# A change to a kernel

A Trainium2 kernel in raw Bass. Each change is traced through the code before it is run; then its result is given, and at the end why.

## The inputs

From the reference program:

~~~python
D_MODEL = 1024
BATCH = 1
SEQ = 512
DEPTH = 1
CHUNK = 64
Q_BLOCK = 128
HEAD_DIM = 64
N_HEADS_SB = 8
N_HEADS_FOX = 8
D_SB = N_HEADS_SB * HEAD_DIM
D_FOX = N_HEADS_FOX * HEAD_DIM
N_BRANCH = 2
IN_SIZES = (D_SB, D_SB, D_SB, D_SB,
            D_FOX, D_FOX, D_FOX, D_FOX,
            N_HEADS_FOX,
            N_BRANCH * D_MODEL)
D_IN = sum(IN_SIZES)
EPS = 1e-6
NEG_BIG = -1e30
N_MEM = 256
MIX_WIDTH = D_MODEL
DA_WIDTH = MIX_WIDTH // 2
CV_WIDTH = MIX_WIDTH - DA_WIDTH
DA_HEADS = 4
DA_VDIM = DA_WIDTH // DA_HEADS
DA_QKDIM = DA_VDIM // 2
ROT_DIM = DA_QKDIM // 4
ROPE_THETA = 500000.0
CV_KERNEL = 31
X_HEADS = 4
X_HEAD_DIM = D_MODEL // X_HEADS
D_FF = 2816
FFN_KERNEL = 3
Q_COLS = DA_HEADS * 2 * DA_QKDIM
K_COLS = DA_HEADS * 2 * DA_QKDIM
V_COLS = DA_HEADS * DA_VDIM
CV_COLS = 2 * CV_WIDTH
IN_COLS = Q_COLS + K_COLS + V_COLS + CV_COLS
_drawn_inputs = setup_inputs
def setup_inputs(seed=0):
    out = dict(first_inputs(seed))
    for name, value in second_inputs(seed + 1).items():
        if name != "x":
            out[name + "_2"] = value
    return out
def setup_inputs(seed=0):
    import zlib
    import numpy as np
    out = dict(_drawn_inputs(seed))
    spreads = {}
    factors = {'norm_g': 5.564,
     'b_gate': 8.0,
     'norm_mix_g_2': 3.1,
     'lam_q1_2': 8.0,
     'lam_k1_2': 2.839,
     'subln_g_2': 5.929,
     'cv_dw_b_2': 3.525,
     'cv_ln_g_2': 6.006,
     'cv_ln_b_2': 6.723,
     'norm_cross_g_2': 8.0,
     'norm_mem_g_2': 8.0,
     'norm_ffn_g_2': 3.988,
     'norm_final_g_2': 2.855}
    for name, (base, spread) in spreads.items():
        noise = np.random.default_rng([zlib.crc32(name.encode()), seed]).standard_normal(out[name].shape)
        drawn = base * np.exp(spread * noise) if base else spread * noise
        out[name] = __import__('jax').numpy.asarray(drawn.astype(out[name].dtype))
    for name, factor in factors.items():
        out[name] = (out[name] * factor).astype(out[name].dtype)
    return out
~~~

## The kernel

This version passes the check below. Parts that the changes do not touch are left out, as marked.

~~~python
from contextlib import ExitStack
import numpy as np
import concourse.bass as bass
from concourse import mybir
F32 = mybir.dt.float32
F32R = mybir.dt.float32r
BF16 = mybir.dt.bfloat16
I32 = mybir.dt.int32
ALU = mybir.AluOpType
ACT = mybir.ActivationFunctionType
AX_X = mybir.AxisListType.X
P = 128
T = 512
# ... lines 14 to 17 left out
NEG = -1e30
# ... lines 19 to 31 left out
N_R = 6
NCON = len(CONSTS) * 128 + 16
def constants():
    i = np.arange(128)
    c = {
        "ident": np.eye(128),
        "tri8": np.where(i[:, None] >= i[None, :], -8.0, 0.0),
        "m8": np.full((128, 128), -8.0),
        "o1024": np.full((128, 128), 2.0 ** -10),
        "o128": np.full((128, 128), 2.0 ** -7),
        "o512": np.full((128, 128), 2.0 ** -9),
        "triu": np.where(i[:, None] <= i[None, :], 1.0, 0.0),
        "one": np.ones((128, 128)),
    }
    rot = np.zeros((128, 128))
    for g in (0, 64):
        for j in range(8):
            rot[g + 8 + j, g + j] = -1.0
            rot[g + j, g + 8 + j] = 1.0
    c["rot"] = rot
    out = np.zeros((128, NCON), np.float32)
    for n, name in enumerate(CONSTS):
        o = n * 128 + (16 if n >= N_R else 0)
        out[:, o:o + 128] = c[name]
# ... lines 56 to 64 stand in the diff
        out[g + 8:g + 16, o + 8] = inv
# ... lines 66 to 80 stand in the diff
    def up(self, *key):
        self.n += self.step
        if self.counting:
            assert key not in self.value, (self.name, key)
            self.value[key] = self.n
        else:
            assert self.value[key] == self.n, (self.name, key)
        return self.sem, self.step
    def at(self, key):
        return self.value[key]
class Nothing:
    def then_inc(self, sem, n):
        return self
class Engine:
    def __init__(self, e=None):
        self.e, self.passed, self.none = e, {}, Nothing()
    def wait_ge(self, signal, *key):
        if self.e is None:
            return
        n = signal.at(key)
        if self.passed.get(signal.name, 0) < n:
            self.passed[signal.name] = n
            self.e.wait_ge(signal.sem, n)
    def mm(self, out, lhs, rhs, start, stop, skip=False):
        return self.none if self.e is None else self.e.matmul(out, lhs, rhs, start=start, stop=stop,
                                                              skip_group_check=skip)
    def turn(self, out, in_, ident):
        return self.none if self.e is None else self.e.transpose(out, in_, ident)
    def fn(self, out, in_, func, **kw):
        return self.none if self.e is None else self.e.activation(out, in_, func, **kw)
# ... lines 111 to 118 left out
    def cp(self, out, in_):
        return self.none if self.e is None else self.e.tensor_copy(out, in_)
# ... lines 121 to 124 left out
    def zero(self, out):
        return self.none if self.e is None else self.e.memset(out, 0.0)
    def dma(self, out, in_):
        return self.none if self.e is None else self.e.dma_start(out, in_)
def f32(ap):
    return ap.bitcast(F32)
D_STEP = {0: (1, 3), 1: (1, 4), 2: (2, 0), 3: (2, 1), 4: (2, 3), 5: (2, 4), 6: (3, 0), 7: (3, 1), 8: (3, 3), 9: (3, 4)}
# ... lines 132 to 142 left out
def unit_order():
# ... lines 144 to 146 left out
    for c, br in ((1, "a"), (2, "a"), (3, "a"), (0, "b")):
# ... lines 148 to 159 left out
    for n in range(16):
        step = D_STEP.get(n, (0, 0))
        more = [("cw", 2 + x // 8, x // 2 % 4) for x in range(done, done + CW_HALVES[n]) if x % 2]
        done += CW_HALVES[n]
        u += [(("dq", "dk")[step[1] // 3], step[0])] if step[1] in (1, 4) else []
# ... lines 165 to 171 left out
    for g, (n0, n1) in enumerate(((0, 9), (9, 17), (17, 22))):
# ... lines 173 to 176 left out
PLACE = {u: j for j, u in enumerate(UNITS)}
# ... lines 178 to 182 left out
C2 = float(np.float32(np.round((2 * np.pi - C1) * 2 ** 20) / 2 ** 20))
C3 = float(2 * np.pi - C1 - C2)
MAGIC = 12582912.0
CO = N_R * 128
def build(nc, args):
# ... lines 188 to 190 left out
    off = [16512]
    def at(name, shape, dt, offset=None):
        nb = int(np.prod(shape[1:])) * (2 if dt == BF16 else 4)
        if offset is None:
            offset = off[0]
            off[0] += (nb + 31) // 32 * 32
        assert offset + nb <= 229344, (name, offset + nb)
        return nc.alloc_sbuf_tensor_at(name, list(shape), dt, offset=offset)
    RAW = [at(f"raw{i}", [P, U], F32) for i in range(RING)]
    WH = [at(f"wh{i}", [P, U], F32R) for i in range(RING)]
    WL = [at(f"wl{i}", [P, U], F32R) for i in range(RING)]
    h0 = off[0]
    HH = at("hh", [P, KC, T], F32R)
    HL = at("hl", [P, KC, T], F32R)
    KVT = at("kvt", [P, KC, T], F32, h0)
    MTh = at("mth", [P, KC, M], F32R, h0 + 16384)
    MTl = at("mtl", [P, KC, M], F32R, h0 + 24576)
# ... lines 208 to 214 stand in the diff
    nrm = at("nrm", [P, 96], F32)
    sq0 = off[0]
    GT = at("gt", [P, T], F32, sq0 + 2048)
    SQh = [at(f"sqh{i}", [P, T], F32R) for i in range(2)]
    SQl = [at(f"sql{i}", [P, T], F32R) for i in range(2)]
    GE = [at(f"ge{i}", [P, T], F32, sq0 + o) for i, o in enumerate((0, 4096, 6144))]
    base = off[0]
    X = at("x", [P, KC, T], F32)
    a1 = off[0]
    off[0] = base
    SPh = at("sph", [P, 1280], F32R)
    SPl = at("spl", [P, 1280], F32R)
    EWh = at("ewh", [P, 1280], F32R)
    EWl = at("ewl", [P, 1280], F32R)
    PTh = at("pth", [P, 4, T], F32R, base)
    PTl = at("ptl", [P, 4, T], F32R, base + 8192)
    VAh = at("vah", [P, 4, T], F32R)
    VAl = at("val", [P, 4, T], F32R)
    vb0 = off[0]
    VBh = at("vbh", [P, 4, T], F32R)
    VBl = at("vbl", [P, 4, T], F32R)
    MEMT = at("memt", [P, KC, M], F32, vb0)
# ... lines 237 to 243 stand in the diff
    MPh = at("mph", [P, M], F32R, yal0 + 4096)
    MPl = at("mpl", [P, M], F32R, yal0 + 5120)
# ... lines 246 to 260 stand in the diff
    RB = at("rb", [P, T], F32)
    b2 = off[0]
    CT = at("ct", [P, T], F32)
    STb = at("stb", [P, T], F32)
    cp0 = off[0]
    CPF = at("cpf", [P, 2, T + 30], F32)
    ac0 = off[0]
    off[0] += 4096
    cp1 = off[0]
    CPAh = at("cpah", [P, 2, T + 30], F32R)
    cp2 = off[0]
    CPAl = at("cpal", [P, 2, T + 30], F32R)
    o_ac, o_yc = (ac0, ac0 + 2048, cp1, cp1 + 2176), (cp0, cp0 + 2176, cp2, cp2 + 2176)
    AC = [at(f"ac{j}", [P, T], F32, o_ac[j]) for j in range(4)]
    LM = at("lm", [P, 384], F32, cp0 + 6912)
    v20 = off[0]
    V2h = at("v2h", [P, 4, T], F32R)
    V2l = at("v2l", [P, 4, T], F32R)
    dq0 = off[0]
# ... lines 280 to 283 left out
    yf0 = off[0]
# ... lines 285 to 294 left out
    off[0] = b2
# ... lines 296 to 299 left out
    off[0] = yf0
# ... lines 301 to 305 left out
    off[0] = b2
# ... lines 307 to 310 left out
    PS = [nc.alloc_psum_tensor(f"ps{i}", [P, T], F32) for i in range(8)]
    signals = []
    def sig(name, step=1):
        signals.append(Signal(name, step))
# ... lines 315 to 322 left out
    s_wh, s_wl, s_unit = sig("s_wh"), sig("s_wl"), sig("s_unit")
    s_sq, s_sqhd, s_sqld, s_sum = sig("s_sq"), sig("s_sqhd"), sig("s_sqld"), sig("s_sum")
    s_add, s_root, s_sqrt, s_spread = sig("s_add"), sig("s_root"), sig("s_sqrt"), sig("s_spread")
    s_conr, s_mk, s_mod, s_ada, s_modp, s_modc, s_gain = (
        sig(n) for n in ("s_conr", "s_mk", "s_mod", "s_ada", "s_modp", "s_modc", "s_gain"))
    s_ht, s_hh, s_hl = sig("s_ht"), sig("s_hh"), sig("s_hl")
    s_vh, s_vl, s_qh, s_ql, s_kh, s_kl, s_sz = (
        sig(n) for n in ("s_vh", "s_vl", "s_qh", "s_ql", "s_kh", "s_kl", "s_sz"))
    s_z, s_relu, s_abs, s_exp, s_ln, s_sp, s_sph, s_spl = (
        sig(n) for n in ("s_z", "s_relu", "s_abs", "s_exp", "s_ln", "s_sp", "s_sph", "s_spl"))
    s_cum, s_ew, s_ewh, s_ewl, s_pv, s_gy, s_yh, s_yl = (
        sig(n) for n in ("s_cum", "s_ew", "s_ewh", "s_ewl", "s_pv", "s_gy", "s_yh", "s_yl"))
    s_fz, s_fd, s_fa, s_fp = sig("s_fz"), sig("s_fd"), sig("s_fa"), sig("s_fp")
# ... lines 336 to 355 left out
    def con_r(name):
        o = CONSTS.index(name) * 128
        return conr[:, o:o + 128]
# ... lines 359 to 364 left out
    def ident(m):
        return con_f("ident").unsqueeze(1).to_broadcast([P, m, 128])
# ... lines 367 to 369 left out
    def tensor_program(pe):
        bank = [None] * 8
# ... lines 372 to 375 left out
        def chunks(name, b, ks, first, last, xh, xl, hs, ls, n=T):
# ... lines 377 to 380 left out
            for k in ks:
                w = slice(k * 128, k * 128 + 128)
# ... lines 383 to 404 left out
        def sums(key, b, ones, p, hs, ls, first, last, n=T):
            pe.wait_ge(hs, *key)
            pe.mm(PS[b][:, 0:n], con_r(ones), SQh[p][:, 0:n], first, False)
            pe.wait_ge(ls, *key)
            pe.mm(PS[b][:, 0:n], con_r(ones), SQl[p][:, 0:n], False, last).then_inc(*s_sum.up(*key))
        def columns(key, b, t, first=True, end=True):
            for n in range(4):
                last = pe.mm(PS[b][:, n:n + 1], t[:, 128 * n:128 * n + 128], con_f("one", 1), first and n == 0, end,
                             skip=True)
            last.then_inc(*s_sum.up(*key))
        def spread(norm, b, cols=None, of=None, m=4):
            take(b)
            pe.wait_ge(s_root, of or norm, "cols")
            cols = ncol(norm, m) if cols is None else cols
            for n in range(m):
# ... lines 420 to 429 stand in the diff
            for f in range(8):
                last = pe.mm(PS[b][:, f:f + 1], ma[:, f * 128:(f + 1) * 128], con_f("one", 1), True, True)
            last.then_inc(*s_modp.up(part))
            bank[b] = (s_modc, (part,))
        def ada_sums(part, b, ma):
            j = PLACE["ada", part, 7]
            pe.wait_ge(s_mod, part, 6)
            for f in range(4):
                pe.mm(PS[b][:, f:f + 1], ma[:, f * 128:(f + 1) * 128], con_f("one", 1), f == 0, False, skip=True)
            pe.wait_ge(l_raw[j % RING], j)
            for f in range(4):
                last = pe.mm(PS[b][:, f:f + 1], RAW[j % RING][:, f * 128:(f + 1) * 128], pcol("c", 7), False, True,
                             skip=True)
# ... lines 443 to 454 left out
        bank[7] = (s_sqrt, ("x",))
        spread("x", 7)
        bank[7] = (s_ht, ("1", 7))
        ada_sums(0, 1, MA2)
        def vproj(br, nm, gen, between=None):
# ... lines 460 to 470 left out
                        hl = HL[:, k, t * 128:(t + 1) * 128]
                        pe.wait_ge(s_hh, gen, k)
                        pe.mm(PS[2 + t][:, :], hh, WH[s][:, kk * T:(kk + 1) * T], k == 0, False)
                        pe.wait_ge(s_wl, (nm, u))
                        pe.mm(PS[2 + t][:, :], hh, WL[s][:, kk * T:(kk + 1) * T], False, False)
                        pe.wait_ge(s_hl, gen, k)
                        last = pe.mm(PS[2 + t][:, :], hl, WH[s][:, kk * T:(kk + 1) * T], False, k == KC - 1)
                    if u == 3 and t != v_rows(br)[3]:
                        last.then_inc(*s_pv.up(br, "v", t))
                last.then_inc(*s_unit.up((nm, u)))
            for t in range(4):
                bank[2 + t] = (s_vl, (br, t))
        def qkz(br, c, what, part):
# ... lines 484 to 490 stand in the diff
            if part:
                bank[b] = (s_gl, (n,))
        def beside_a(br, c, m, even):
            if even:
                qkz(br, c, "q", 0)
                qkz(br, c, "q", 1)
            else:
                qkz(br, c, "k", 1)
                qkz(br, c, "z", 0)
        def beside_b(br, c, m, even):
            if even:
                gate(2 * m, 0)
                gate(2 * m, 1)
                qkz(br, c, "k", 0)
            else:
                qkz(br, c, "z", 1)
# ... lines 507 to 525 stand in the diff
                b, n = 2 + i, T - 128 * i
                take(b)
                for j in range(3, i - 1, -1):
                    nj = T - 128 * j
                    o, w = PS[b][:, 128 * (j - i):n], con_r("tri8" if i == j else "m8")
                    pe.wait_ge(s_sph, h, j)
                    pe.mm(o, w, SPh[:, OFF[j]:OFF[j] + nj], False, False, skip=True)
                    pe.wait_ge(s_spl, h, j)
                    last = pe.mm(o, w, SPl[:, OFF[j]:OFF[j] + nj], False, j == i, skip=True)
                last.then_inc(*s_cum.up(h, i))
                bank[b] = (s_ew, (h, i))
        def pv_a(h):
            c, b = h // 2, 6 + h % 2
            take(b)
# ... lines 540 to 551 left out
        def forget(u):
# ... lines 553 to 555 left out
            if u == 2:
                pe.wait_ge(s_fd, "log")
# ... lines 558 to 560 left out
            if u == 3:
                pe.wait_ge(s_fd, "turned")
# ... lines 563 to 567 left out
                bank[1] = (s_fd, ("f",))
# ... lines 569 to 575 left out
        bank[6] = (s_root, ("mem", "mult"))
# ... lines 577 to 581 left out
        spread("mem", 6, m=2)
        bank[6] = (s_root, ("mem", "out"))
        qk_a(0)
        for h in range(8):
            br, c = z_step(h)
            if h == 0:
                beside_a(br, c, h // 2, h % 2 == 0)
            cum_a(h)
            if h:
                beside_a(br, c, h // 2, h % 2 == 0)
            if h < 7:
                qk_a(h + 1)
            pv_a(h)
# ... lines 595 to 615 stand in the diff
            for j in range(nj):
                last = pe.turn(PS[b][:, 128 * j:128 * j + 128], t[:, 128 * j:128 * j + 128], con_f("ident"))
            last.then_inc(*s_turn.up(*key))
            bank[b] = (s_ptl, key)
        def turn_b(h):
            for i in (3, 2, 1, 0):
                pe.wait_ge(s_pn, "b", h, i)
                turn(2 + i, i + 1, TM[3 - i], "b", h, i)
        def pv_b(h):
            c, b = h // 2, 6 + h % 2
            take(b)
            for i in (3, 2, 1, 0):
                pe.wait_ge(s_ptl, "b", h, i)
# ... lines 629 to 653 left out
        def oproj(name, br, b0, yh, yl):
            s = PLACE[name] % RING
            for g in range(2):
                take(b0 + g)
                pe.wait_ge(s_wh, name)
                for k in range(4):
                    w = slice(k * 256 + g * 128, k * 256 + g * 128 + 128)
# ... lines 661 to 678 left out
        def out_proj(nm, gen, banks, xh, xl, hs, ls, following, lead=0, end=None, both=False):
            def add(f):
# ... lines 681 to 683 left out
                for x, g in enumerate((gen, gen + "2")):
# ... lines 685 to 708 left out
        bank[6] = (s_root, ("m2", "col"))
        hproj("m", ("u", 4), 1)
        spread("m", 7, sm[:, 64:68], "m2")
        bank[7] = (s_root, ("m", "out"))
# ... lines 713 to 724 left out
        def dproj(h, step):
            b, nm = 0, ("dq", "dk")[step // 3]
            if step % 3 < 2:
                hhalf("m", (nm, h), step % 3, b)
# ... lines 729 to 734 left out
        def cw(j, q, part):
# ... lines 736 to 742 left out
            for x in TAPS[q][4 * part:4 * part + 4]:
                w = slice(128 * (x % 8), 128 * (x % 8) + 128)
# ... lines 745 to 749 left out
                last.then_inc(*s_unit.up(("cw", j, q)))
                if q == 3:
                    bank[1] = (s_ac, (j,))
        def qk_d(n):
            h, i = n // 4, n % 4
            p, m = h % 2, 128 * (i + 1)
            pe.wait_ge(s_dl, "dq", h)
            pe.wait_ge(s_dl, "dk", h)
            for c in range(2):
                b, r = 2 + 2 * (n % 2) + c, 64 * c
                qh, ql = (x[p][r:r + 64, 128 * i:128 * i + 128] for x in (DQh, DQl))
                kh, kl = (x[p][r:r + 64, 0:m] for x in (DKh, DKl))
                take(b)
# ... lines 763 to 769 stand in the diff
            turn(6, n % 4 + 1, TM[n % 3], "d", n)
        def pv_d(s):
            h, q, js = s // 2, s % 2, 2 * (s % 2) + 2
            take(7)
            pe.wait_ge(s_ptl, "d", 2 * s)
            pe.wait_ge(s_ptl, "d", 2 * s + 1)
            for j in range(js):
                o = max(0, 128 * j - 256 * q)
                vh, vl = (x[:, j, h * 128:(h + 1) * 128] for x in (V2h, V2l))
                pe.wait_ge(s_vl, "d", j)
                pe.mm(PS[7][:, o:256], vh, ATh[:, j, o:256], j == 0, False)
                pe.mm(PS[7][:, o:256], vh, ATl[:, j, o:256], False, False)
                last = pe.mm(PS[7][:, o:256], vl, ATh[:, j, o:256], False, j == js - 1)
# ... lines 783 to 793 left out
        def kv(p, x):
# ... lines 795 to 802 left out
            if p < 4:
                o = PS[1][:, M * x:M * x + M]
                for k in range(KC):
                    w = slice(128 * k, 128 * k + 128)
# ... lines 807 to 809 left out
            else:
                for m in range(2):
                    o, r = PS[1][:, M * m:M * m + M], slice(128 * m, 128 * m + 128)
                    for kk in range(4):
                        k, w = 4 * x + kk, slice(256 * kk, 256 * kk + 256)
# ... lines 815 to 854 left out
        for n in range(16):
            h, step = d_step(n)
            if n % 2 == 0:
# ... lines 858 to 867 left out
                if step is not None:
                    dproj(h, step)
                if n > KV_STEP:
                    kv(n - KV_STEP, 0)
            else:
                if step is not None:
                    dproj(h, step)
# ... lines 875 to 882 left out
            if step in (1, 4):
                dproj(h, step + 1)
# ... lines 885 to 907 left out
        bank[0] = (s_cqx, (0,))
# ... lines 909 to 914 left out
        bank[7] = (s_root, ("c", "out"))
        cq(2)
        def qk_c(h):
            p = h % 2
            for i in range(4):
# ... lines 920 to 929 left out
                last.then_inc(*s_z.up("c", h, i))
# ... lines 931 to 971 left out
        def up(f, b):
            hproj("f", ("up", f), b)
            bank[b] = (s_cb, (f,))
# ... lines 975 to 992 left out
        bank[0] = (s_cb, (0,))
# ... lines 994 to 996 left out
        bank[7] = (s_root, ("f", "out"))
        for g, (n0, n1) in enumerate(((0, 9), (9, 17), (17, 22))):
# ... lines 999 to 1002 left out
        bank[7] = (s_sqrt, ("o",))
# ... lines 1004 to 1012 left out
    def sb_pair(h, i):
        x, c0, n = {3: 0, 2: 2, 1: 0, 0: 4}[i], 128 if i == 1 else 0, T - 128 * i
        return sb_tile(h, x)[:, c0:c0 + n], sb_tile(h, x + 1)[:, c0:c0 + n]
# ... lines 1016 to 1024 left out
        return 4 + f % (3 if g == 2 else 2)
    def up_bank(n):
        return 2 * n if n < 3 else 2 * ((n - 3) % 2)
    def z_step(h):
        c, br = h // 2 + 1, "a"
        return (br, c) if c < 4 else ("b", 0)
    def d_step(n):
        return D_STEP.get(n, (0, None))
    def qkz_bank(br, c, what):
        return {"q": 0, "k": 1, "z": 7}[what] if (br, c) == ("a", 0) else {"q": 0, "k": 0, "z": 1}[what]
    def cq_bank(f):
        return 6 if f == 2 else f % 2
    def cw_done(n):
# ... lines 1038 to 1043 stand in the diff
        return ("b", 2 * c - 3, 0) if c >= 2 else ("a", 2 * c + 5, 0)
    def before_z(br, c):
        if br == "a":
            return ("a", c - 2) if c >= 2 else None
        return ("b", c - 2) if c >= 2 else ("a", c + 2)
    def scalar_program(act):
        def hi(name):
            j = PLACE[name]
            if j >= N_ADA + RING:
                act.wait_ge(s_unit, UNITS[j - RING])
            act.wait_ge(l_raw[j % RING], j)
            act.fn(WH[j % RING][:, :], RAW[j % RING][:, :], ACT.Copy).then_inc(*s_wh.up(name))
        def refill(name):
# ... lines 1057 to 1081 left out
        def vproj(br, nm, dh):
            for u in range(4):
                if u == 3:
                    for t in v_rows(br):
                        if br == "b":
                            act.wait_ge(l_mout[t // 2], 0)
                        if t != v_rows(br)[3]:
                            act.wait_ge(s_pv, br, "v", t)
                        else:
                            act.wait_ge(s_unit, (nm, 3))
                        if br == "d":
                            act.wait_ge(s_root, "m2", "cols")
                            act.fn(dh[:, t, :], PS[2 + t][:, :], ACT.Copy,
                                   scale=sm[:, 64 + t:65 + t]).then_inc(*s_vh.up(br, t))
                        else:
                            act.fn(dh[:, t, :], PS[2 + t][:, :], ACT.Copy).then_inc(*s_vh.up(br, t))
                refill((nm, u))
        def qk_high(br, c, what):
            p = c % 2
# ... lines 1101 to 1108 stand in the diff
            if br == "a" and c < 2:
                act.wait_ge(s_hl, "1", 7)
            else:
                act.wait_ge(s_yl, *before_z(br, c))
            act.fn(SZ[c % 2][:, :], PS[qkz_bank(br, c, "z")][:, :], ACT.Silu).then_inc(*s_sz.up(br, c))
            refill((br + "z", c))
        def gate(n):
            act.wait_ge(s_unit, gate_unit(n))
            if n >= 3:
                act.wait_ge(l_kept[n % 3], n - 3)
            act.fn(GE[n % 3][:, :], PS[1 - n % 2][:, :], ACT.Identity,
                   bias=pcol("b_gate", gate_unit(n)[1])).then_inc(*s_gl.up(n))
            refill(gate_unit(n))
# ... lines 1122 to 1153 left out
        for h in range(8):
# ... lines 1155 to 1165 left out
            if h < 4:
                act.wait_ge(s_mx, 2 * h + 1)
                act.fn(MEMh[:, 2 * h:2 * h + 2, :], MEMT[:, 2 * h:2 * h + 2, :], ACT.Copy).then_inc(*s_mxh.up(h))
        refill(("f", 0))
        act.wait_ge(s_fd, "logit")
# ... lines 1171 to 1176 left out
        def qk_b(h):
            for i in (3, 2, 1, 0):
# ... lines 1179 to 1181 left out
                else:
                    act.wait_ge(s_fd, "ft")
# ... lines 1184 to 1186 left out
            for i in (3, 2, 1, 0):
                n, k = 128 * (i + 1), 4 * h + 3 - i
                act.wait_ge(s_rc, "b", h, i)
                act.fn(TM[3 - i][:, 0:n], TM[3 - i][:, 0:n], ACT.Copy, scale=scol(k, 3)).then_inc(*s_pn.up("b", h, i))
        def turn_b(h):
            for i in (3, 2, 1, 0):
# ... lines 1193 to 1197 left out
                act.fn(PTh[:, 0:i + 1, 128 * i:128 * i + 128],
                       PS[2 + i][:, 0:128 * (i + 1)].rearrange("p (j t) -> p j t", j=i + 1),
                       ACT.Copy).then_inc(*s_pth.up("b", h, i))
# ... lines 1201 to 1218 left out
        def residual(gen, f, gain, t, before):
            act.wait_ge(s_x, gen, f)
            act.wait_ge(s_unit, before)
            act.fn(HH[:, f, :], X[:, f, :], ACT.Copy, scale=gain).then_inc(*s_hh.up(gen, f))
# ... lines 1223 to 1266 left out
        def dproj(h, step):
            b, nm = 0, ("dq", "dk")[step // 3]
            if step % 3 != 1:
# ... lines 1270 to 1274 left out
            act.fn(RTh[:, :], PS[b][:, :], ACT.Copy).then_inc(*s_rh.up(nm, h))
# ... lines 1276 to 1288 left out
        def join_d(n):
            m, t1 = 128 * (n % 4 + 1), TM[3 + n % 2]
            act.wait_ge(s_rc, "d", n, 0)
            act.fn(t1[:, 0:m], t1[:, 0:m], ACT.Copy, scale=scol(2 * n, 3)).then_inc(*s_pn.up("d", n))
        def turn_d(n):
# ... lines 1294 to 1297 left out
            act.fn(ATh[:, 0:i + 1, o:o + 128], PS[6][:, 0:128 * (i + 1)].rearrange("p (j t) -> p j t", j=i + 1),
                   ACT.Copy).then_inc(*s_pth.up("d", n))
        def pv_d(s):
# ... lines 1301 to 1303 left out
            act.fn(YF[:, h, 256 * q:256 * q + 256], PS[7][:, 0:256], ACT.Copy).then_inc(*s_yf.up(s))
# ... lines 1305 to 1310 left out
        def kv(p):
            act.wait_ge(s_unit, kv_units(p)[1])
            act.wait_ge(s_unit, ("dk", 3))
            act.fn(KVT[:, p, :], PS[1][:, :], ACT.Copy).then_inc(*s_kv.up(p))
# ... lines 1315 to 1325 left out
        for n in range(16):
            h, step = d_step(n)
# ... lines 1328 to 1336 left out
            if step is not None:
                dproj(h, step)
# ... lines 1339 to 1378 left out
        def k_high(h):
            if h >= 2:
                act.wait_ge(s_z, "c", h - 2, 3)
            act.fn(CKh[h % 2][:, :, :], KV[:, h, :].rearrange("p (g m) -> p g m", g=2), ACT.Copy).then_inc(*s_ckh.up(h))
        def v_high(h):
# ... lines 1384 to 1387 left out
            act.fn(CVh[h % 2][:, :, :], KV[:, 4 + h, :].rearrange("p (g m) -> p g m", g=2),
                   ACT.Copy).then_inc(*s_cvh.up(h))
# ... lines 1390 to 1415 left out
        def turn_c(h):
            for i in range(4):
# ... lines 1418 to 1420 left out
                act.fn(CPh[:, :, 128 * i:128 * i + 128], PS[2 + i][:, 0:256].rearrange("p (j t) -> p j t", j=2),
                       ACT.Copy).then_inc(*s_pth.up("c", h, i))
        def pv_c(h):
            for g in range(2):
                act.wait_ge(s_cql, 2 * h + g)
                act.wait_ge(s_pv, "c", h, g)
                act.fn(Oh[:, 2 * h + g, :], PS[6 + g][:, :], ACT.Copy).then_inc(*s_oh.up(2 * h + g))
# ... lines 1428 to 1451 left out
        def conv(f, n, t):
# ... lines 1453 to 1458 left out
            act.fn(t[:, :], CB[(2 * n + (f >= 22)) % 4][:, 2:2 + T], ACT.Copy,
# ... lines 1460 to 1462 left out
        for g, (n0, n1) in enumerate(((0, 9), (9, 17), (17, 22))):
# ... lines 1464 to 1484 left out
    def vector_program(dve):
        def split_low(l, src, h, key, s_l):
            dve.tt(l, src, f32(h), ALU.subtract).then_inc(*s_l.up(*key))
        def root_cols(norm, b, t, key, m=4):
# ... lines 1489 to 1493 left out
        def cols_out(norm, b, key):
            dve.wait_ge(s_sum, *key)
            dve.cp(ncol(norm), PS[b][:, 0:4]).then_inc(*s_root.up(norm, "col"))
# ... lines 1497 to 1499 left out
        def spread_out(norm, b, d, n=T):
            dve.wait_ge(s_spread, norm)
            dve.cp(d, PS[b][:, 0:n]).then_inc(*s_root.up(norm, "out"))
        def parts_of(key, t, p):
            dve.cp(SQh[p][:, :], t).then_inc(*s_sqhd.up(*key))
# ... lines 1505 to 1519 left out
        def mod_step(part, k, ma):
# ... lines 1521 to 1525 left out
            else:
                w = slice(512 if k == 7 and part == 0 else 0, U)
# ... lines 1528 to 1533 left out
        def row(k):
# ... lines 1535 to 1551 left out
        dve.wait_ge(s_gain, "g")
        dve.wait_ge(s_spread, "x")
        row(0)
        row(1)
        mod_out(0, 1)
        dve.wait_ge(s_modc, 0)
        for k in range(KC):
            dve.wait_ge(s_hh, "1", k)
            dve.wait_ge(s_ht, "1", k)
            dve.stt(HL[:, k, :], TM[(3 + k) % 7][:, :], sm[:, k:k + 1], f32(HH[:, k, :]), ALU.add,
                    ALU.subtract).then_inc(*s_hl.up("1", k))
            if k < 6:
                row(k + 2)
# ... lines 1565 to 1572 stand in the diff
                if br == "d":
                    dve.stt(dl[:, t, :], PS[2 + t][:, :], sm[:, 64 + t:65 + t], f32(dh[:, t, :]), ALU.mult,
                            ALU.subtract).then_inc(*s_vl.up(br, t))
                else:
# ... lines 1577 to 1588 stand in the diff
            dve.wait_ge(s_pv, br, h)
            dve.wait_ge(s_sz, br, c)
            dve.tt(z[r:r + 64, :], PS[6 + h % 2][r:r + 64, :], z[r:r + 64, :], ALU.mult).then_inc(*s_gy.up(br, h))
            if h % 2:
                dve.wait_ge(s_gy, br, h)
                if br == "b":
                    dve.wait_ge(s_pv, "a", 7)
                dve.cp(dh[:, c, :], z[:, :]).then_inc(*s_yh.up(br, c))
                dve.wait_ge(s_yh, br, c)
                dve.tt(dl[:, c, :], z[:, :], f32(dh[:, c, :]), ALU.subtract).then_inc(*s_yl.up(br, c))
        def qk_a(h):
            for i in (3, 2, 1, 0):
                n, (s1, s2) = T - 128 * i, sb_pair(h, i)
                dve.wait_ge(s_z, "a", h, i)
# ... lines 1603 to 1605 left out
            for i in (3, 2, 1, 0):
# ... lines 1607 to 1612 left out
                dve.cp(SPh[:, OFF[i]:OFF[i] + n], s2).then_inc(*s_sph.up(h, i))
# ... lines 1614 to 1616 left out
        def cum_a(h):
            for i in (3, 2, 1, 0):
# ... lines 1619 to 1622 left out
                dve.cp(EWh[:, OFF[i]:OFF[i] + n], e[:, 0:n]).then_inc(*s_ewh.up(h, i))
# ... lines 1624 to 1629 left out
        dve.cp(MPh[:, :], MAC[:, :]).then_inc(*s_sqhd.up("mem"))
        dve.wait_ge(s_sqhd, "mem")
        split_low(MPl[:, :], MAC[:, :], MPh[:, :], ("mem",), s_sqld)
# ... lines 1633 to 1653 left out
        f0, f1 = TM[0][0:8, :], TM[1][0:8, :]
        dve.wait_ge(s_unit, ("f", 0))
        dve.ts(f1, PS[1][0:8, :], pcol("b_forget", 0, 8), ALU.add).then_inc(*s_fd.up("logit"))
        dve.wait_ge(s_fa, "abs")
        dve.wait_ge(s_fd, "logit")
        dve.ts(f1, f1, 0.0, ALU.min).then_inc(*s_fd.up("neg"))
        dve.wait_ge(s_fa, "ln")
        dve.wait_ge(s_fd, "neg")
        dve.tt(f1, f1, f0, ALU.subtract).then_inc(*s_fd.up("log"))
        dve.wait_ge(s_fp, "turn")
        dve.cp(TM[0][:, 0:32], PS[1][:, 0:32]).then_inc(*s_fd.up("turned"))
        dve.wait_ge(s_fp, "sum")
        dve.ts(f1, PS[1][0:8, :], -8.0, ALU.mult).then_inc(*s_fd.up("f"))
        dve.wait_ge(s_fz, 0)
        dve.wait_ge(s_fd, "f")
        dve.cp(FT[0:8, :], f1).then_inc(*s_fd.up("fh"))
# ... lines 1670 to 1679 stand in the diff
            dve.wait_ge(s_max, *key)
            dve.ts(scol(k, 1), scol(k, 0), scale, ALU.mult).then_inc(*s_bias.up(*key))
        def share(key, k):
            dve.wait_ge(s_pe, *key)
            dve.recip(scol(k, 3), scol(k, 2)).then_inc(*s_rc.up(*key))
        def qk_b(h):
            for i in (3, 2, 1, 0):
                top(("b", h, i), 4 * h + 3 - i, 2 + i, 128 * (i + 1), 0.125)
            for i in (3, 2, 1, 0):
                share(("b", h, i), 4 * h + 3 - i)
        def turn_b(h):
            for i in (3, 2, 1, 0):
                o = slice(128 * i, 128 * i + 128)
                dve.wait_ge(s_pth, "b", h, i)
                split_low(PTl[:, 0:i + 1, o], PS[2 + i][:, 0:128 * (i + 1)].rearrange("p (j t) -> p j t", j=i + 1),
# ... lines 1695 to 1719 left out
        for f in range(KC):
            t0, t1 = TM[2 * (f % 3)], TM[2 * (f % 3) + 1]
            for x, t in enumerate((t0, t1)):
# ... lines 1723 to 1729 left out
            dve.cp(mg((VBh, MG2h), f), t0[:, :]).then_inc(*s_mh.up(f))
        dve.tt(sm[:, 40:48], prow("final_g", 8), prow("norm_mix_g_2", 8), ALU.mult).then_inc(*s_fm.up(0))
        def tables(n):
            if n == 1:
                dve.wait_ge(l_pos, 0)
                dve.wait_ge(s_unit, ("ob", 3))
                dve.cp(STb[:, :], CT[:, :].bitcast(I32)).then_inc(*s_tab.up(0))
# ... lines 1737 to 1739 left out
                dve.ts(CT[:, :], STb[:, :], float(1 / (2 * np.pi)), ALU.mult, MAGIC, ALU.add).then_inc(*s_tab.up(2))
# ... lines 1741 to 1758 left out
            if n == 4:
                dve.wait_ge(s_taba, "abs")
                dve.ts(CT[:, :], CT[:, :], -1.0, ALU.mult, float(np.pi / 2), ALU.add).then_inc(*s_tab.up("c"))
# ... lines 1762 to 1816 left out
        for j in range(4):
# ... lines 1818 to 1827 left out
            else:
                dve.tt(t1, t1, t2, ALU.mult).then_inc(*s_cp.up(j))
                dve.wait_ge(s_cp, j)
                dve.cp(CPAh[:, j - 2, 30:30 + T], t1).then_inc(*s_cph.up(j))
                dve.wait_ge(s_cph, j)
                split_low(CPAl[:, j - 2, 30:30 + T], t1, CPAh[:, j - 2, 30:30 + T], (j,), s_cpl)
# ... lines 1834 to 1838 left out
        def dproj(h, step):
            b, nm = 0, ("dq", "dk")[step // 3]
            dh, dl = ((DQh, DQl), (DKh, DKl))[step // 3]
            p = h % 2
            if step % 3 == 1:
                dve.wait_ge(s_rh, nm, h)
                split_low(RTl[:, :], PS[b][:, :], RTh[:, :], (nm, h), s_rl)
                dve.wait_ge(s_tab, "st")
                dve.tt(TM[5][:, :], PS[b][:, :], CT[:, :], ALU.mult).then_inc(*s_rx.up(nm, h, 1))
            if step % 3 == 2:
# ... lines 1849 to 1853 left out
                if h >= 2:
                    dve.wait_ge(s_z, "d", 4 * h - 5, 1)
                dve.cp(dh[p][:, :], TM[6][:, :]).then_inc(*s_dh.up(nm, h))
                dve.wait_ge(s_dh, nm, h)
                split_low(dl[p][:, :], TM[6][:, :], dh[p][:, :], (nm, h), s_dl)
# ... lines 1859 to 1870 left out
        def turn_d(n):
            i, o = n % 4, 128 * (n % 2)
            dve.wait_ge(s_pth, "d", n)
            split_low(ATl[:, 0:i + 1, o:o + 128], PS[6][:, 0:128 * (i + 1)].rearrange("p (j t) -> p j t", j=i + 1),
# ... lines 1875 to 1883 left out
        def sub_high(h):
            dve.wait_ge(s_sub, h)
            dve.wait_ge(s_z, "d", 11, 1)
            dve.cp(YDh[:, h, :], YF[:, h, :]).then_inc(*s_ydh.up(h))
# ... lines 1888 to 1920 left out
        for n in range(16):
            h, step = d_step(n)
            if step is not None:
                dproj(h, step)
# ... lines 1925 to 1933 left out
            if step in (1, 4):
                dproj(h, step + 1)
# ... lines 1936 to 1961 left out
        for j in range(4):
            dve.wait_ge(s_lna, j)
            dve.cp(YCh[j][:, :], AC[j][:, :]).then_inc(*s_ych.up(j))
# ... lines 1965 to 1969 left out
        def k_low(h):
            dve.wait_ge(s_ckh, h)
            split_low(CKl[h % 2][:, :, :], KV[:, h, :].rearrange("p (g m) -> p g m", g=2), CKh[h % 2][:, :, :], (h,), s_ckl)
        def v_low_c(h):
            dve.wait_ge(s_cvh, h)
            split_low(CVl[h % 2][:, :, :], KV[:, 4 + h, :].rearrange("p (g m) -> p g m", g=2), CVh[h % 2][:, :, :], (h,),
# ... lines 1976 to 1988 left out
        def cq(f):
# ... lines 1990 to 1994 left out
            dve.cp(Oh[:, f, :], t).then_inc(*s_cqh.up(f))
            dve.wait_ge(s_cqh, f)
            split_low(Ol[:, f, :], t, Oh[:, f, :], (f,), s_cql)
# ... lines 1998 to 2005 left out
        def turn_c(h):
            for i in range(4):
                dve.wait_ge(s_pth, "c", h, i)
                split_low(CPl[:, :, 128 * i:128 * i + 128], PS[2 + i][:, 0:256].rearrange("p (j t) -> p j t", j=2),
                          CPh[:, :, 128 * i:128 * i + 128], ("c", h, i), s_ptl)
        def pv_c(h):
            for f in (2 * h, 2 * h + 1):
                dve.wait_ge(s_oh, f)
                split_low(Ol[:, f, :], PS[6 + f % 2][:, :], Oh[:, f, :], (f,), s_ol)
# ... lines 2015 to 2060 left out
        for g, (n0, n1) in enumerate(((0, 9), (9, 17), (17, 22))):
            for n in range(n0, n1):
# ... lines 2063 to 2071 left out
                dve.cp(ZH[:, n % NZ, :], t2).then_inc(*s_zh.up(n))
# ... lines 2073 to 2082 left out
    def pool_program(pool):
        def low(name):
            j = PLACE[name]
            pool.wait_ge(l_raw[j % RING], j)
            if j >= N_ADA + RING:
                pool.wait_ge(s_unit, UNITS[j - RING])
            pool.wait_ge(s_wh, name)
            for o in range(0, U, 256):
                w = slice(o, o + 256)
                last = pool.tt(WL[j % RING][:, w], RAW[j % RING][:, w], f32(WH[j % RING][:, w]), ALU.subtract)
            last.then_inc(*s_wl.up(name))
        def refill(name):
            if PLACE[name] + RING < len(UNITS):
# ... lines 2096 to 2101 stand in the diff
            refill(name)
        pool.zero(f32(FT[:, :])).then_inc(*s_fz.up(0))
        for name in UNITS[PLACE["az", 0] + 1:PLACE["oa", 0]]:
            refill(name)
            for h in range(4):
                if name == gate_unit(h):
                    pool.wait_ge(s_mxh, h)
                    parts(MEMl[:, 2 * h:2 * h + 2, :], MEMT[:, 2 * h:2 * h + 2, :], MEMh[:, 2 * h:2 * h + 2, :], (h,), s_mxl)
        for u in range(4):
            refill(("oa", u))
            refill(("ob", u))
            for f in (2 * u, 2 * u + 1):
                pool.wait_ge(s_mh, f)
# ... lines 2115 to 2121 left out
        pool.zero(CPF[:, :, 0:30]).then_inc(*s_pad.up(0))
        pool.zero(f32(CPAh[:, :, 0:30])).then_inc(*s_pad.up(1))
        pool.zero(f32(CPAl[:, :, 0:30])).then_inc(*s_pad.up(2))
# ... lines 2125 to 2143 left out
        for i in range(4):
            pool.zero(CB[i][:, 0:2]).then_inc(*s_cbz.up(i))
        for g, (n0, n1) in enumerate(((0, 9), (9, 17), (17, 22))):
# ... lines 2147 to 2156 left out
    def sync_program(sp):
# ... lines 2158 to 2177 left out
        sp.dma(con_raw[:, :], con[:, CO:NCON]).then_inc(*l_con.up(0))
# ... lines 2179 to 2196 left out
        for j in range(RING, len(UNITS)):
# ... lines 2198 to 2200 left out
            for k, first in enumerate((0, 2, 5, 7, 10, 12, 14, 15)):
# ... lines 2202 to 2217 left out
            if j == N_ADA + 2:
                sp.dma(CONT[:, :], con[:, 0:CO + 8]).then_inc(*l_cont.up(0))
                sp.dma(MKR[:, :], msk).then_inc(*l_msk.up(0))
# ... lines 2221 to 2227 left out
            if j == PLACE["dk", 3] + 2 * RING:
                sp.wait_ge(s_unit, ("dk", 3))
                for x, t in enumerate((MTh, MTl)):
                    sp.wait_ge(l_mout[x], 0)
                    sp.dma(f32(t[:, :, :]).rearrange("p k m -> p (k m)"), kept_m[x, :, :]).then_inc(*l_min[x].up(0))
            if j == PLACE["cv", 3, 1] + 2 * RING:
                sp.wait_ge(s_pv, "d", 7)
                for x, (p0, p1) in enumerate(((0, 6), (6, 8))):
# ... lines 2236 to 2254 left out
def pack_units(order, w):
    def cols(a, c0, n=128, k0=0, nk=8):
        blk = a[128 * k0:128 * (k0 + nk), c0:c0 + n]
        if blk.shape[1] < n:
            blk = np.concatenate([blk, np.zeros((blk.shape[0], n - blk.shape[1]), blk.dtype)], axis=1)
# ... lines 2260 to 2263 left out
    res = np.zeros((len(order), 128, U), np.float32)
    for n, u in enumerate(order):
# ... lines 2266 to 2289 left out
        elif k == "cw":
            b = np.zeros((128, U), np.float32)
            for i, x in enumerate(TAPS[u[2]]):
                np.fill_diagonal(b[:, 128 * i:128 * i + 128], w["cv_dw_w_2"][0][x, 128 * u[1]:128 * u[1] + 128])
# ... lines 2294 to 2309 left out
def pack_params(w):
    res = np.zeros((128, NPAR), np.float32)
    for name, n in PARAMS:
        a = np.asarray(w[name])
# ... lines 2314 to 2323 left out
def kernel(**inputs):
    import concourse.bacc as bacc
    from concourse.bass_utils import run_bass_kernel_spmd
    w = {k: np.asarray(v) for k, v in inputs.items()}
    arrays = {
        "units": pack_units(UNITS, w),
        "gate_w": np.ascontiguousarray(w["w_ada"][0][:, 2048:3072].reshape(KC, 128, 1024)),
# ... lines 2331 to 2333 left out
        "xin": np.ascontiguousarray(w["x"][0].T.reshape(KC, 128, T).transpose(1, 0, 2)),
        "memin": np.ascontiguousarray(w["mem_2"][0].T.reshape(KC, 128, M).transpose(1, 0, 2)),
        "posin": np.ascontiguousarray(np.broadcast_to(w["positions_2"][0], (128, T))),
        "lamin": np.ascontiguousarray(np.broadcast_to(np.concatenate(
# ... lines 2338 to 2345 left out
    return np.ascontiguousarray(r.results[0]["out"].T).reshape(1, T, D)
~~~

## The check

Each version is built for the chip and then run in the instruction-level simulator with its race detector on. The run must end, and the outputs must be finite and agree with the reference within bounds. A version can fail by a data race, a semaphore race, a deadlock, NaN or inf, wrong values, a read of memory that it has not written, or a refusal by the build. The simulator fills memory that was never written with NaN and refuses most reads of bytes that still belong to an earlier tile.

## Change 1, to the kernel above

~~~diff
--- before.py
+++ after.py
@@ -56,9 +56,7 @@
     o = N_R * 128
     for h in range(8):
         out[h, o + h] = 1.0
-        out[32 + h, o + h] = 1.0
         out[64 + h, o + h] = 1.0
-        out[96 + h, o + h] = 1.0
     inv = np.power(np.float32(500000.0), -(np.arange(0, 16, 2, dtype=np.float32) / np.float32(16)))
     for g in (0, 64):
         out[g:g + 8, o + 8] = inv
@@ -66,15 +64,8 @@
     out[:, o + 9] = EPS
     return out
 def masks():
-    k = np.arange(128) % 64
-    i = np.arange(128)
-    out = np.zeros((128, 1024), np.float32)
-    for g in range(2):
-        row = (k + 64 * g)[:, None]
-        out[:, g * 128:g * 128 + 128] = row == i[None, :]
-        out[:, 256 + g * 128:384 + g * 128] = np.where(row >= i[None, :], NEG, 0.0)
-        out[:, 512 + g * 128:640 + g * 128] = np.where(i[None, :] > row, NEG, 0.0)
-    return out
+    row, i = np.arange(128)[:, None], np.arange(128)[None, :]
+    return np.concatenate([row == i, np.where(row >= i, NEG, 0.0), np.where(i > row, NEG, 0.0)], axis=1).astype(np.float32)
 class Signal:
     def __init__(self, name, step=1):
         self.name, self.step, self.sem, self.n, self.value, self.counting = name, step, None, 0, {}, True
@@ -208,7 +199,7 @@
     TM = [at(f"tm{i}", [P, T], F32) for i in range(7)]
     conr = at("conr", [P, CO + 8], F32R)
     con_raw = at("con_raw", [P, NCON - CO], F32)
-    MK = at("mk", [P, 768], BF16)
+    MK = at("mk", [P, 384], BF16)
     par_sb = at("par_sb", [P, NPAR], F32)
     sm = at("sm", [P, 96], F32)
     stat = at("stat", [P, 64], F32)
@@ -237,7 +228,7 @@
     MEMl = at("meml", [P, KC, M], F32R, vb0)
     MSQ = at("msq", [P, KC, M], F32, vb0 + 8192)
     MEMh = at("memh", [P, KC, M], F32R, vb0 + 8192)
-    MKR = at("mkr", [P, 1024], F32, off[0])
+    MKR = at("mkr", [P, 384], F32, off[0])
     YAh = at("yah", [P, 4, T], F32R)
     yal0 = off[0]
     YAl = at("yal", [P, 4, T], F32R)
@@ -246,15 +237,14 @@
     MAC = at("mac", [P, M], F32, yal0 + 6144)
     MRB = at("mrb", [P, M], F32, yal0 + 7168)
     qk0 = off[0]
-    Qh = [at(f"qh{i}", [P, T], F32R) for i in range(2)]
-    Ql = [at(f"ql{i}", [P, T], F32R) for i in range(2)]
-    Kh = [at(f"kh{i}", [P, T], F32R) for i in range(2)]
-    Kl = [at(f"kl{i}", [P, T], F32R) for i in range(2)]
+    K2 = [[at(f"k2_{i}{x}", [P, T], F32R) for x in range(2)] for i in range(2)]
+    Q2 = [[at(f"q2_{i}{x}", [P, T], F32R) for x in range(2)] for i in range(2)]
+    QL0 = [[at(f"ql0_{i}{x}", [P, T], F32R) for x in range(2)] for i in range(2)]
     MG2h = at("mg2h", [P, 4, T], F32R, qk0)
     MG2l = at("mg2l", [P, 4, T], F32R, qk0 + 8192)
     CONT = at("cont", [P, CO + 8], F32, qk0)
     SZ = [at(f"sz{i}", [P, T], F32) for i in range(2)]
-    FT = at("ft", [104, T], F32R)
+    FT = at("ft", [P, T], F32R)
     MA = at("ma", [P, U], F32, a1)
     MA2 = at("ma2", [P, U], F32, a1 + 4096)
     off[0] = a1
@@ -420,10 +410,8 @@
                 last = pe.mm(PS[b][:, 128 * n:128 * n + 128], cols[:, n:n + 1].to_broadcast([P, 128]), con_f("ident"),
                              n == 0, n == m - 1, skip=True)
             last.then_inc(*s_spread.up(norm))
-        def mask(b, c0, r, m0, *key):
-            pe.mm(PS[b][:, c0:c0 + 128], MK[r:r + 64, 0:128], MK[r:r + 64, m0:m0 + 128], False, False)
-            pe.mm(PS[b][:, c0:c0 + 128], MK[r:r + 64, 128:256], MK[r:r + 64, m0 + 128:m0 + 256], False,
-                  True).then_inc(*s_z.up(*key))
+        def mask(b, c0, m0, *key):
+            pe.mm(PS[b][:, c0:c0 + 128], MK[:, 0:128], MK[:, m0:m0 + 128], False, True).then_inc(*s_z.up(*key))
         def mod_end(part, b, ma):
             take(b)
             pe.wait_ge(s_mod, part, 7)
@@ -484,7 +472,7 @@
             b = qkz_bank(br, c, what)
             hhalf("1", (br + what, c), part, b)
             if part:
-                bank[b] = ({"q": s_ql, "k": s_kl, "z": s_sz}[what], (br, c))
+                bank[b] = (s_sz, (br, c)) if what == "z" else ({"q": s_ql, "k": s_kl}[what], (br, c, 1))
         def gate(n, part):
             b = 1 - n % 2
             hhalf("1", gate_unit(n), part, b)
@@ -507,19 +495,17 @@
                 gate(2 * m + 1, 0)
                 gate(2 * m + 1, 1)
         def qk_a(h):
-            c, r, p = h // 2, 64 * (h % 2), (h // 2) % 2
-            pe.wait_ge(s_ql, "a", c)
-            pe.wait_ge(s_kl, "a", c)
-            pe.wait_ge(s_mk, 1)
+            c, p, x = h // 2, (h // 2) % 2, h % 2
+            pe.wait_ge(s_ql, "a", c, x)
+            pe.wait_ge(s_kl, "a", c, x)
+            pe.wait_ge(s_fz, "low")
+            pe.wait_ge(s_mk, 0)
             for i in (3, 2, 1, 0):
-                b, n = 2 + i, T - 128 * i
-                kh, kl = (x[p][r:r + 64, i * 128:(i + 1) * 128] for x in (Kh, Kl))
-                qh, ql = (x[p][r:r + 64, i * 128:T] for x in (Qh, Ql))
+                b, n, k2 = 2 + i, T - 128 * i, K2[p][x][:, i * 128:(i + 1) * 128]
                 take(b)
-                pe.mm(PS[b][:, 0:n], kh, qh, True, False)
-                pe.mm(PS[b][:, 0:n], kh, ql, False, False)
-                pe.mm(PS[b][:, 0:n], kl, qh, False, False)
-                mask(b, 0, r, 256, "a", h, i)
+                pe.mm(PS[b][:, 0:n], k2, Q2[p][x][:, i * 128:T], True, False)
+                pe.mm(PS[b][:, 0:n], k2, QL0[p][x][:, i * 128:T], False, False)
+                mask(b, 0, 128, "a", h, i)
                 bank[b] = (s_abs, (h, i))
         def cum_a(h):
             for i in (3, 2, 1, 0):
@@ -595,21 +581,17 @@
             beside_b(br, c, h // 2, h % 2 == 0)
         vproj("b", "bv", "1", forget)
         def qk_b(h):
-            c, r, p = h // 2, 64 * (h % 2), (h // 2) % 2
-            pe.wait_ge(s_ql, "b", c)
-            pe.wait_ge(s_kl, "b", c)
+            c, p, x = h // 2, (h // 2) % 2, h % 2
+            pe.wait_ge(s_ql, "b", c, x)
+            pe.wait_ge(s_kl, "b", c, x)
             pe.wait_ge(s_fd, "ft")
             for i in (3, 2, 1, 0):
-                b, n = 2 + i, 128 * (i + 1)
-                qh, ql = (x[p][r:r + 64, i * 128:(i + 1) * 128] for x in (Qh, Ql))
-                kh, kl = (x[p][r:r + 64, 0:n] for x in (Kh, Kl))
+                b, n, w = 2 + i, 128 * (i + 1), slice(i * 128, (i + 1) * 128)
                 take(b)
-                pe.mm(PS[b][:, 0:n], qh, kh, True, False)
-                pe.mm(PS[b][:, 0:n], qh, kl, False, False)
-                pe.mm(PS[b][:, 0:n], ql, kh, False, False)
-                pe.mm(PS[b][:, 0:n], conr[r:r + 40, CO + h:CO + h + 1].to_broadcast([40, 128]), FT[r:r + 40, 0:n],
-                      False, False)
-                mask(b, 128 * i, r, 512, "b", h, i)
+                pe.mm(PS[b][:, 0:n], Q2[p][x][:, w], K2[p][x][:, 0:n], True, False)
+                pe.mm(PS[b][:, 0:n], QL0[p][x][:, w], K2[p][x][:, 0:n], False, False)
+                pe.mm(PS[b][:, 0:n], conr[0:72, CO + h:CO + h + 1].to_broadcast([72, 128]), FT[0:72, 0:n], False, False)
+                mask(b, 128 * i, 256, "b", h, i)
                 bank[b] = (s_pe, ("b", h, i))
         def turn(b, nj, t, *key):
             take(b)
@@ -763,7 +745,7 @@
                 pe.mm(PS[b][:, 0:m], qh, kh, True, False)
                 pe.mm(PS[b][:, 0:m], qh, kl, False, False)
                 pe.mm(PS[b][:, 0:m], ql, kh, False, False)
-                mask(b, 128 * i, r, 512, "d", n, c)
+                mask(b, 128 * i, 256, "d", n, c)
                 bank[b] = (s_pe, ("d", n, c))
         def turn_d(n):
             pe.wait_ge(s_dn, n)
@@ -1038,6 +1020,7 @@
         return CW_BEFORE + sum(CW_HALVES[:n])
     def square_tile(f, x=0, m=1):
         return TM[x + m * (1 + (f - 1) % 2 if f else 0)]
+    HALVES = ((slice(0, 64), slice(64, 128)), (slice(64, 128), slice(0, 64)))
     def before_q(br, c):
         if br == "a":
             return ("a", 2 * c - 3, 0) if c >= 2 else None
@@ -1101,8 +1084,13 @@
             act.wait_ge(s_unit, (br + what, c))
             if before_q(br, c):
                 act.wait_ge(s_z, *before_q(br, c))
-            d, s = {"q": (Qh, s_qh), "k": (Kh, s_kh)}[what]
-            act.fn(d[p][:, :], PS[qkz_bank(br, c, what)][:, :], ACT.Copy).then_inc(*s.up(br, c))
+            b = PS[qkz_bank(br, c, what)]
+            for x, (own, other) in enumerate(HALVES):
+                if what == "k":
+                    act.fn(K2[p][x][own, :], b[own, :], ACT.Copy).then_inc(*s_kh.up(br, c, x))
+                else:
+                    act.fn(Q2[p][x][own, :], b[own, :], ACT.Copy)
+                    act.fn(Q2[p][x][other, :], b[own, :], ACT.Copy).then_inc(*s_qh.up(br, c, x))
             refill((br + what, c))
         def z_gate(br, c):
             act.wait_ge(s_unit, (br + "z", c))
@@ -1565,8 +1553,7 @@
         dve.wait_ge(l_cont, 0)
         dve.cp(conr[:, :], CONT[:, :]).then_inc(*s_conr.up(0))
         dve.wait_ge(l_msk, 0)
-        dve.cp(MK[:, 0:512], MKR[:, 0:512]).then_inc(*s_mk.up(0))
-        dve.cp(MK[:, 512:768], MKR[:, 512:768]).then_inc(*s_mk.up(1))
+        dve.cp(MK[:, :], MKR[:, :]).then_inc(*s_mk.up(0))
         def v_low(br, dh, dl):
             for t in v_rows(br):
                 dve.wait_ge(s_vh, br, t)
@@ -1577,12 +1564,14 @@
                     split_low(dl[:, t, :], PS[2 + t][:, :], dh[:, t, :], (br, t), s_vl)
         def qk_low(br, c, step):
             p = c % 2
-            if step == 1:
-                dve.wait_ge(s_qh, br, c)
-                split_low(Ql[p][:, :], PS[qkz_bank(br, c, "q")][:, :], Qh[p][:, :], (br, c), s_ql)
-            if step == 3:
-                dve.wait_ge(s_kh, br, c)
-                split_low(Kl[p][:, :], PS[qkz_bank(br, c, "k")][:, :], Kh[p][:, :], (br, c), s_kl)
+            for x, (own, other) in enumerate(HALVES):
+                if step == 1:
+                    dve.wait_ge(s_fz, "low")
+                    dve.wait_ge(s_qh, br, c, x)
+                    split_low(QL0[p][x][own, :], PS[qkz_bank(br, c, "q")][own, :], Q2[p][x][own, :], (br, c, x), s_ql)
+                if step == 3:
+                    dve.wait_ge(s_kh, br, c, x)
+                    split_low(K2[p][x][other, :], PS[qkz_bank(br, c, "k")][own, :], K2[p][x][own, :], (br, c, x), s_kl)
         def gate_y(br, h, dh, dl):
             c, z = h // 2, SZ[(h // 2) % 2]
             r = 64 * (h % 2)
@@ -1670,10 +1659,7 @@
         dve.wait_ge(s_fd, "fh")
         dve.tt(f0, f1, f32(FT[0:8, :]), ALU.subtract).then_inc(*s_fd.up("fl"))
         dve.wait_ge(s_fd, "fl")
-        dve.cp(FT[32:40, :], f0).then_inc(*s_fd.up("fl2"))
-        dve.cp(FT[64:72, :], f32(FT[0:8, :])).then_inc(*s_fd.up("fh2"))
-        dve.wait_ge(s_fd, "fl2")
-        dve.cp(FT[96:104, :], f32(FT[32:40, :])).then_inc(*s_fd.up("ft"))
+        dve.cp(FT[64:72, :], f0).then_inc(*s_fd.up("ft"))
         def top(key, k, b, n, scale):
             dve.wait_ge(s_z, *key)
             dve.red(scol(k, 0), PS[b][:, 0:n], ALU.max, negate=True).then_inc(*s_max.up(*key))
@@ -2096,6 +2082,9 @@
                 low(UNITS[PLACE[name] + RING])
         def parts(l, src, h, key, s_l):
             pool.tt(l, src, f32(h), ALU.subtract).then_inc(*s_l.up(*key))
+        for t in (*QL0[0], *QL0[1]):
+            last = pool.zero(f32(t[:, :]))
+        last.then_inc(*s_fz.up("low"))
         for j in range(N_ADA, N_ADA + RING):
             low(UNITS[j])
         for name in UNITS[N_ADA:PLACE["az", 0] + 1]:
~~~

### Trace

1. The diff, hunk by hunk.
 - Constants: selector ones stay only on rows `h` and `64 + h`.
 - `masks()`: 384 columns (identity, `row >= i`, `i > row`).
 - `MK` goes 768 to 384 columns, `MKR` 1024 to 384.
 - `Qh/Ql/Kh/Kl` (8 tiles) become `K2`, `Q2`, `QL0` (12 tiles); `FT` becomes `[P, T]`.
 - `mask`: one 128-row matmul, still one `s_z` increment.
 - `qkz`: the bank release takes key `(br, c, 1)`.
 - `qk_a`, `qk_b`: 128-row operands, a 72-row forget term; `qk_d`: only the mask call changes.
 - `HALVES` is added.
 - `qk_high`, `qk_low`: work per half, keys `(br, c, x)`.
 - `s_mk` keeps one key; `FT` gets its low part at rows 64:72.
 - Pool clears four `QL0` tiles under `s_fz` "low".

2. Algebra. For x = 0, own is rows 0:64. `K2` holds kh on own and kl on other; `Q2` holds qh on both; `QL0` holds ql on own and 0 on other. `K2`·`Q2` gives kh·qh + kl·qh, and `K2`·`QL0` gives kh·ql. These are the three old products. For x = 1 the halves swap on both sides, and own is 64:128, where an odd head's rows lie. `qk_b` exchanges stationary and moving operands; its sums are equal.

3. Masks. Identity transposed times `MK[:, m0:m0+128]` returns the mask. In `qk_a` m0 = 128 is `row >= i`, formerly 256. In b and d m0 = 256 is `i > row`, formerly 512. The largest slice ends at 384, the new width. Bool joined with floats and cast to float32 gives finite numbers, and 0 times -1e30 is 0.

4. Forget term. `conr[0:72, CO + h]` has ones at rows h and 64 + h and zeros between. `FT` rows 0:8 hold the high part and 64:72 get `f0`, the low part. Are rows 8:64 ever unwritten? `pool.zero(f32(FT[:, :]))` covers all 128 rows, and vector waits `s_fz` key 0 before `FT[0:8]`. With "low" counted first, key 0 has value 2 and "low" value 1. Pool issues in that order. The removed "fl2" wait guarded only a copy that is gone; `dve.wait_ge(s_fd, "fl")` still precedes the read of `f0`. "ft" is the last increment, so the PE wait on it needs "fh" and "fl" too.

5. Is every byte of `QL0` written before PE reads it? Pool writes 4 full tiles, the last memset increments "low". Vector waits "low" before overwriting own, and PE waits "low", `s_ql (a, c, x)` and `s_kl`. Each own half is rewritten at each c; other halves stay zero unless something aliases them. `MG2h` and `MG2l` cover qk0 to qk0 + 16384, exactly `K2` and `Q2` (4 × 2048 each). `CONT` is 776 × 4 = 3104 bytes, inside the `K2[0]` pair. `QL0` begins at qk0 + 16384, clear of both. `MA`, `MA2` and `X` lie far below.

6. `CONT` now lies under K tiles instead of `Qh`. ACT must not write them before `conr` is copied. The old first writer was the q copy; the wait protecting it is in omitted PE lines. Steps 1 for q and 3 for k suggest that k follows q, so such a protection would still precede it. The deciding line is not shown.

7. Reuse. At a, c = 2, ACT waits `s_z (a, 1, 0)`: head 1 is the last reader of p = 0, and i = 0 its last score. At c = 3 it is head 3. For b, c = 0 waits head 5 and c = 1 head 7. At c = 3 of b it is `(b, 3, 0)`. Vector writes follow `s_qh`/`s_kh`, hence the same wait.

8. ACT issues two copies for q and only the second increments `s_qh`, while vector's subtraction reads what the first wrote. ScalarE's queue is strict FIFO according to the Trainium skill's PSUM page, but FIFO issue alone is not a completion claim. Does the second's completion cover the first? Both are engine instructions of one in-order pipeline; the page's danger is an increment on a sequencer nop, which this is not. The skill does not state completion order for ACT outright, so a small doubt remains.

9. PSUM collision. After x = 0, vector reads bank rows 0:64 while ACT may read rows 64:128 of the same bank for x = 1. This overlap is new: formerly vector waited for the whole bank. The Trainium skill, on PSUM bank collisions, counts collisions by bank and 32-partition quadrant and measured different quadrants clean. Quadrants 0,1 and 2,3 are disjoint. Vector's x = 1 read waits for `s_qh (.., 1)`, after both ACT reads of rows 64:128. PE's next use of the bank waits key `(br, c, 1)`, which requires the x = 0 increment as well.

10. Operand rules. ACT copies PSUM 0:64 to SBUF 64:128 and back: both starts are 0 or 64, 64 rows. The old `FT[32:40]` copy shows a shifted output in use. The `split_low` for K has one PSUM and one SBUF input on the same start, output on the other half, so the two-SBUF-input quadrant hazard does not arise.

11. `qk_d`: three 64-row matmuls on rows r, then a 128-row mask in the same bank. Could they be concurrent row tiles? The mask spans row groups 0 to 3, including those in use, and matmuls start and complete in program order. For c = 1 the mask still shares the upper groups. The values accumulate as before.

12. Space. Phase A from base: 20480 + 16384 + 16384 + 16384 + 24576 + 4096 + 2048 = 100352. Up to base, with `MK` at 768 and U taken as 1024 from `MA`/`MA2`: 78304 + 12288·RING + 4·NPAR. RING 4 gives 227808 + 4·NPAR against 229344, so NPAR up to 384 fits; RING 3 is easy. RING and NPAR are not printed, so this stays a risk.

13. `SZ` and `FT` move up 8192 bytes, so later tiles from `a1` may overlie different bytes. Those around `YF` belong to the d phase, after b's projections; the omitted allocations prevent a complete check. Leftover waits on "fl2", "fh2" or `s_mk` 1 are not seen in printed lines.

14. Weighing. No printed line gives a fault. The riskiest new access is vector reading half a bank while ACT reads the other half, closed by the `HALVES` slices on disjoint quadrants and the per-half `s_qh`/`s_kh` waits. Behind it stand the tight space sum and the `CONT` alias. The forecast is a pass.

Verdict before the run: it passes the check (chance of passing: 75 in 100).

### Result

The version passed the check. It also gave the right result on a Trainium2 chip.

## Why change 1 passed

A near version failed with a data race:

~~~text
RaceCondition: Serialization hazard (Pool instruction with Q7 core 0 writing SBUF partitions 64-79 then Pool instruction with Q7 core 4 writing SBUF partitions 64-79): the earlier instruction is Pool instruction #7 and engine Pool is only synchronized with Pool instructions through #4 when the current instruction issues; two Q7 cores both reading, or both writing, the same 16 SBUF partitions at the same time can corrupt data and hang the Pool engine (seen on trn2 hardware). Make the Pool engine wait for the earlier instruction's completion before it issues the current one.
Earlier instruction:
[cut]
~~~

From that version to this one:

~~~diff
--- before.py
+++ after.py
@@ -245,5 +245,5 @@
     CONT = at("cont", [P, CO + 8], F32, qk0)
     SZ = [at(f"sz{i}", [P, T], F32) for i in range(2)]
-    FT = at("ft", [72, T], F32R)
+    FT = at("ft", [P, T], F32R)
     MA = at("ma", [P, U], F32, a1)
     MA2 = at("ma2", [P, U], F32, a1 + 4096)
@@ -1567,4 +1567,5 @@
             for x, (own, other) in enumerate(HALVES):
                 if step == 1:
+                    dve.wait_ge(s_fz, "low")
                     dve.wait_ge(s_qh, br, c, x)
                     split_low(QL0[p][x][own, :], PS[qkz_bank(br, c, "q")][own, :], Q2[p][x][own, :], (br, c, x), s_ql)
@@ -2082,7 +2083,6 @@
         def parts(l, src, h, key, s_l):
             pool.tt(l, src, f32(h), ALU.subtract).then_inc(*s_l.up(*key))
-        for i in range(2):
-            for x, (own, other) in enumerate(HALVES):
-                last = pool.zero(f32(QL0[i][x][other, :]))
+        for t in (*QL0[0], *QL0[1]):
+            last = pool.zero(f32(t[:, :]))
         last.then_inc(*s_fz.up("low"))
         for j in range(N_ADA, N_ADA + RING):
~~~

The change adds Pool memsets on `QL0`, and their start partition was the fragile choice. `for t in (*QL0[0], *QL0[1])` with `pool.zero(f32(t[:, :]))` starts each at partition 0 over 128 rows, so core 4 serves partitions 64-79 there and in the full-height `pool.tt` of `low`. Each core therefore meets only its own rows.

The near version cleared `QL0[i][x][other, :]`. For x = 0 `other` is `slice(64, 128)`, and cores are counted from the operand's start, so core 0 wrote 64-79. A later Pool instruction starting at 0 gives those partitions to core 4. The message names cores 0 and 4 and instruction #7; the second instruction is likely the first `pool.tt` of `low`, since the text is cut. Its waits (`l_raw`, `s_wh`) do not order it after the memsets. The different addresses do not help: the rule in the message concerns partitions.

Full-height clearing also overwrites the `own` half that vector fills. `dve.wait_ge(s_fz, "low")` before `split_low(QL0...)` orders that write. The deciding rule comes from the message, which calls the hazard seen on trn2 hardware.

The trace in hindsight. The forecast was right. Step 5 came nearest: it noted "4 full tiles" and the "low" waits, which close the overwrite, but no step considered Pool's cores against the neighbouring `pool.tt`. Step 14 therefore named the PSUM half-bank overlap as riskiest, and the Pool memsets were the place that broke in the near version.

Step 13 is false in absolute terms: "move up 8192 bytes" holds against `a1`; `MK` shrank by 768 bytes, so the real move is 7424. Step 12's 100352, 78304 and 227808 recount correctly, with nine constants assumed.

Steps 6, 12 and 13 rested on left-out lines, step 6 partly on a guess. The simulator pass and the correct chip result settle the space, the `CONT` alias, and step 8's doubt for these runs.

To carry over. When a change adds Pool memsets or other Pool compute on partial partitions, map cores from each operand's start partition and compare with unsynchronised Pool neighbours, even at other addresses. When such a memset is widened to full height, check that the other engine's write to the newly covered rows waits for it.
